# Two-stage transformer with neighbourhood, differential, latent and grouped attention plus gating

A Trainium2 kernel in raw Bass, and a series of changes to it. Each change is traced through the code, then its result is given.

The kernel runs two layers of a first block, with neighbourhood, differential and latent attention merged through gates and followed by a feed-forward part, and then two layers of a second block with attention and spatial gating. The sync engine streams weight pieces into a ring of three raw slots; the Scalar engine writes a high part of each piece to one of four split slots, and the Vector engine writes the low part. The Tensor engine multiplies and transposes into eight PSUM banks, which Scalar and Vector evict into `m.proj`, `m.gate` and the operand buffers, while Pool computes reciprocal roots and loads small parameters. Every engine has its own program, and hand-counted semaphores order each producer before its readers and each reader before the next overwrite.

## The inputs

The reference program's inputs, by name, type and shape:

~~~text
x: float32 [1, 256, 1024]
ln_in_g: float32 [1024]
ln_in_b: float32 [1024]
w_in: float32 [2, 1024, 6816]
b_gate: float32 [2, 3072]
na_rpb: float32 [2, 8, 15, 31]
diff_lambda: float32 [2, 4, 64]
diff_subln_g: float32 [2, 128]
mla_q_norm_g: float32 [2, 384]
mla_kv_norm_g: float32 [2, 256]
w_mla_qb: float32 [2, 384, 768]
w_mla_kvb: float32 [2, 256, 1024]
w_branch: float32 [2, 3, 512, 1024]
w_out: float32 [2, 1024, 1024]
ln1_g: float32 [2, 1024]
ln1_b: float32 [2, 1024]
w_ffn_in: float32 [2, 1024, 5632]
w_ffn_out: float32 [2, 2816, 1024]
ln2_g: float32 [2, 1024]
ln2_b: float32 [2, 1024]
attn_norm_g_2: float32 [2, 1024]
w_in_2: float32 [2, 1024, 1792]
q_norm_g_2: float32 [2, 64]
k_norm_g_2: float32 [2, 64]
sg_norm_g_2: float32 [2, 8, 64]
sg_w_2: float32 [2, 8, 128, 128]
sg_b_2: float32 [2, 8, 128]
attn_out_g_2: float32 [2, 512]
sg_out_g_2: float32 [2, 512]
w_o_2: float32 [2, 1024, 1024]
ffn_norm_g_2: float32 [2, 1024]
w_up_2: float32 [2, 1024, 5632]
conv_w_2: float32 [2, 3, 5632]
conv_b_2: float32 [2, 5632]
w_down_2: float32 [2, 2816, 1024]
~~~

## The kernel

This version passes the check below. Parts that the changes do not touch are left out, as marked.

~~~python
from contextlib import ExitStack
from collections import defaultdict, namedtuple
from itertools import chain
import math
import concourse.bass as bass
from concourse import mybir
F32 = mybir.dt.float32
F32R = mybir.dt.float32r
BF16 = mybir.dt.bfloat16
ALU = mybir.AluOpType
ACT = mybir.ActivationFunctionType
AX = mybir.AxisListType
P = 128
S = 256
D = 1024
DEPTH = 2
RING = 3
SPLIT = 4
PIECE = 2048
FF = 2816
FC = 256
NSTEP = FF // FC
NA_W, DIFF_W = 1536, 1536
MLA_Q, MLA_KV, MLA_R = 384, 256, 32
MLA_COL = NA_W + DIFF_W
PROJ = MLA_COL + MLA_Q + MLA_KV + MLA_R
D_IN = PROJ + 3 * D
IN2 = 1792
ALPHA = (2 * DEPTH) ** 0.25
LN_EPS, RMS_EPS = 1e-5, 1e-6
C = NA_W
SBUF = (
# ... lines 33 to 35 left out
    ("proj", [P, 2, PROJ], F32), ("gate", [P, 2, 2 * D], F32), ("vec", [P, 2 * D], F32),
    ("rpb", [P, 8, 2, S], F32), ("qk", [P, 2, 2 * S], F32), ("prob", [P, 4, 2, S], F32),
    ("probT", [P, 2, 2 * S], F32), ("ident", [P, P], F32),
    ("rope", [P, 2, 112], F32), ("half", [P, 16], F32), ("small", [P, 64], F32),
    ("bn", [P, 2, 2, 6], F32), ("mv", [P, 2, 2], F32), ("rs", [P, 8, 2], F32), ("ri", [P, 8, 2], F32),
    ("negm", [P, 4, 2, 2], F32), ("pcol", [P, 32], F32), ("lamc", [P, 2], F32),
)
SEMS = (
    "raw0", "raw1", "raw2",
    "w_hi", "w_lo", "w_used",
    "th0_sum",
    "free0", "free1", "free2",
    "x_in", "par", "vec", "lay", "gate_b", "gate_b2", "ln_in", "ffn_in", "stored",
    "init",
    "dve_step", "act_step", "pool_step",
    "moments", "moments2", "rstd",
    "normed",
    "turned", "turn_hi", "turn_lo",
    "gate_tanh", "merged",
    "rotated", "subln", "lam", "lam_exp",
    "qk_turned", "qk_out", "scored", "negm", "exped", "p_turned", "p_out", "mixed", "heads_out",
    "probs_in", "probs_turned", "probs_out", "heads_mixed", "pairs_mixed", "pair_hi", "pair_out",
    "latent_out", "k_out",
    "up_in", "hidden", "h_turned", "h_hi", "h_lo", "x_sum",
    "proj_out", "sg_in", "sg_mixed", "sg_added", "sg_out", "conv_up", "conv_in", "conv_sum", "conv_tanh", "conv_out",
)
Sems = namedtuple("Sems", SEMS)
Tensors = namedtuple("Tensors", [n for n, _, _ in SBUF] + ["ps", "down", "cw", "sgw", "brow"])
Kernel = namedtuple("Kernel", "nc t out m s raws free size first after call bank halves seen")
class Count(defaultdict):
    def __init__(self):
        super().__init__(int)
    def up(self, name, n=1):
        self[name] += n
        return self[name]
def ffn_names(b, L):
    seq = [((b, L, "up", 0), (PIECE, PIECE))]
    for c in range(1, NSTEP):
        seq += [((b, L, "up", c), (PIECE, PIECE)), ((b, L, "dn", c - 1), (PIECE,))]
    return seq + [((b, L, "dn", NSTEP - 1), (PIECE,))]
# ... lines 76 to 97 left out
def spread(ap, shape, axis=1):
    return ap.unsqueeze(axis).broadcast_to(shape)
def build(nc, t, out):
# ... lines 101 to 104 left out
    with ExitStack() as ctx:
        sb = [ctx.enter_context(nc.sbuf_tensor(name, shape, dt)) for name, shape, dt in SBUF]
        ps = ctx.enter_context(nc.psum_tensor("ps", [P, 8, 512], F32))
# ... lines 108 to 112 left out
        s = Sems(*[ctx.enter_context(nc.semaphore(name)) for name in SEMS])
# ... lines 114 to 120 left out
def sync_program(k):
# ... lines 122 to 150 left out
    def load_rows(w, sizes):
        wv = w.rearrange("(k p) n -> p k n", p=P)
        kt = 0
        for kts in sizes:
            load_piece(wv[:, kt:kt + kts, :], kts, D)
            kt += kts
    def load_parameters(L):
        for dst, src in ((m.pcol[:, 0:16], t["pcol2"][L]), (m.sgw, t["sgw"][L]),
                         (m.brow, t["brow2"][L:L + 1, :].broadcast_to([P, D + 640]))):
            SP.dma_start(dst, src).then_inc(s.par, 16)
    def out_of_psum(name):
        for th in range(2):
            bank, nth = k.bank[name, th]
            SP.wait_ge(k.free[bank], nth)
    SP.dma_start(m.x[:], t["x"][0].rearrange("(h p) c -> p h c", p=P)).then_inc(s.x_in, 16)
    for dst, src in ((m.ident[:], t["ident"]), (m.rope[:], t["rope"].rearrange("(h p) c -> p h c", p=P))):
        SP.dma_start(dst, src).then_inc(s.par, 16)
    for L in range(DEPTH):
        w1 = t["w_in"][L].rearrange("(k p) n -> p k n", p=P)
        def load_cols(c0, width):
            for kt in (0, 4):
                load_piece(w1[:, kt:kt + 4, c0:c0 + width], 4, width)
        def load_block(w, kts, c0, width):
            load_piece(w.rearrange("(k p) n -> p k n", p=P)[:, kts[0]:kts[1], c0:c0 + width], kts[1] - kts[0], width)
        def load_gates(i):
            for j in range(2):
                load_cols(PROJ + i * D + j * 512, 512)
        def load_branch(i):
            for j in range(2):
                load_block(t["w_branch"][L, i], (0, 4), j * 512, 512)
# ... lines 181 to 229 left out
def pool_program(k):
    PO, t, m, s = k.nc.gpsimd, k.t, k.m, k.s
    n = Count()
    def rsqrt(sem, dst, hv, mul, eps):
        PO.wait_ge(sem, n.up(sem.name))
        PO.tensor_scalar(dst, dst, mul, eps, ALU.mult, ALU.add).then_inc(s.pool_step, 1)
        PO.wait_ge(s.pool_step, n.up("step"))
        PO.tensor_tensor(dst, dst, hv, ALU.pow).then_inc(s.rstd, 1)
    def rsqrt_moment(th):
        PO.wait_ge(s.moments, n.up("moments"))
        dst = m.small[:, th:th + 1]
        PO.tensor_scalar(dst, m.mv[:, th, 1:2], 1.0, LN_EPS, ALU.mult, ALU.add).then_inc(s.pool_step, 1)
        PO.wait_ge(s.pool_step, n.up("step"))
        PO.tensor_tensor(dst, dst, m.half[:, 0:1], ALU.pow).then_inc(s.rstd, 1)
    def rows(o, w):
        return m.small[:, o:o + w], m.half[:, 0:w]
    PO.wait_ge(s.init, 1)
    for th in range(2):
        rsqrt_moment(th)
    def load_bias(L):
        PO.dma_start(m.rpb[:], t["rpb"][L]).then_inc(s.lay, 16)
    load_bias(0)
    for L in range(DEPTH):
        PO.dma_start(m.pcol[:, 0:6], t["pcol1"][L]).then_inc(s.lay, 16)
        PO.dma_start(m.lamc[:], t["lamc"][L:L + 1, :].broadcast_to([P, 2])).then_inc(s.lay, 16)
        PO.dma_start(m.gate[:, 0, 0:256], t["lam"][L:L + 1, :].broadcast_to([P, 256])).then_inc(s.lay, 16)
        PO.wait_ge(s.lay, 64 * (L + 1))
        PO.wait_ge(s.normed, 8 * L + 4)
        PO.dma_start(m.vec[:], t["b_gate"][L:L + 1, 0:2 * D].broadcast_to([P, 2 * D])).then_inc(s.gate_b, 16)
        rsqrt(s.moments, *rows(24, 2), 1.0 / MLA_Q, RMS_EPS)
        rsqrt(s.moments, *rows(26, 2), 1.0 / MLA_KV, RMS_EPS)
        rsqrt(s.moments, *rows(16, 8), 1.0 / P, RMS_EPS)
        if L + 1 < DEPTH:
            PO.wait_ge(s.negm, 24 * L + 8)
            load_bias(L + 1)
        for i in range(2):
            for th in range(2):
                rsqrt_moment(th)
    for L in range(DEPTH):
        for th in range(2):
            rsqrt(s.moments2, *rows(th, 1), 1.0 / D, RMS_EPS)
        PO.wait_ge(s.moments2, n.up("moments2"))
        ssq = m.small[:, 32:52].rearrange("p (t h) -> p t h", t=2)
        PO.tensor_scalar(ssq, ssq, 1.0 / 64, RMS_EPS, ALU.mult, ALU.add).then_inc(s.pool_step, 1)
        PO.wait_ge(s.pool_step, n.up("step"))
        PO.tensor_tensor(ssq[:, 0, :], ssq[:, 0, :], m.half[:, 0:10], ALU.pow)
        PO.tensor_tensor(ssq[:, 1, :], ssq[:, 1, :], m.half[:, 0:10], ALU.pow).then_inc(s.rstd, 1)
        rsqrt(s.moments2, *rows(0, 16), 1.0 / 64, RMS_EPS)
        rsqrt(s.moments2, *rows(26, 2), 1.0 / 512, RMS_EPS)
# ... lines 279 to 281 left out
def tensor_program(k):
# ... lines 283 to 285 left out
    def gemm(name, kts, outs, width, stat, first=True, last=True, kt0=0, toff=0, turn=None, ths=(0, 1)):
# ... lines 287 to 292 left out
        for th in ths:
            kt = kt0
            if turn:
                PE.wait_ge(s.turn_lo, n["turn_lo"])
            for i, c in enumerate(kts):
                hi, lo = views[i]
# ... lines 299 to 317 left out
    def wide(banks, width):
        return lambda th: [ps[:, banks[th], 0:width]]
    def narrow(th):
        return [ps[:, 4 + 2 * th + b, :] for b in range(2)]
    xT, aT, bT = (m.xTh, m.xTl), (m.aTh, m.aTl), (m.bTh, m.bTl)
    def x_cols(kt, th):
        return m.x[:, th, kt * P:(kt + 1) * P]
    def gate_cols(kt, th):
        return m.gate[:, th, kt * P:(kt + 1) * P]
    def turn_quarter(src, th, n4):
        bank = ps[:, 4 + 2 * th + n4, :].rearrange("p (k s) -> p k s", k=4)
        for kt in range(4):
            mm = PE.transpose(bank[:, kt, :], src(4 * n4 + kt, th), m.ident[:])
        mm.then_inc(s.turned, 1)
        return n.up("turn_lo")
    def turn_normed(src):
        def turn(th):
            for n4 in range(2):
                PE.wait_ge(s.normed, n.up("normed"))
                turn_quarter(src, th, n4)
        return turn
    def turn_blocks(src, nkt, bank0):
        for b in range((nkt + 1) // 2):
            bank = ps[:, bank0 + b, :].rearrange("p (k s) -> p k s", k=2)
            for kt in range(2 * b, min(2 * b + 2, nkt)):
                for th in range(2):
                    mm = PE.transpose(bank[:, kt % 2, th * P:(th + 1) * P], src(kt, th), m.ident[:])
            mm.then_inc(s.turned, 1)
    def half(name, th, kts, width, stat, toff=0, before=None):
        i0, b = k.first[name], n.up("halves") % 3
        if used[b]:
            PE.wait_ge(k.free[b], used[b])
        used[b] += 1
        k.bank[name, th] = (b, used[b])
# ... lines 352 to 374 left out
    def chunk(name, kts, width, stat, toff=0, before=None):
        return chain(*[half(name, th, kts, width, stat, toff, before) for th in range(2)])
    def mark(point):
        k.seen[point] = (n["pieces"], len(k.halves))
    def out_of_psum(name):
        for th in range(2):
            bank, nth = k.bank[name, th]
            PE.wait_ge(k.free[bank], nth)
    def filler(stage, steps, share):
        def fill(*point, rest=False):
# ... lines 385 to 392 left out
    def turn_pair(g0, g, q, kk):
        if g0 + g:
            PE.wait_ge(s.qk_out, g0 + g)
        for j, c in enumerate((q, kk)):
            for th in range(2):
                mm = PE.transpose(ps[:, 6, j * S + th * P:j * S + (th + 1) * P], m.proj[:, th, c:c + P], m.ident[:])
        mm.then_inc(s.qk_turned, 1)
# ... lines 400 to 488 left out
        def up(c, turn=None, ths=(0, 1)):
            gemm((b, L, "up", c), (4, 4), wide((0, 1), 2 * FC), 2 * FC, xT, turn=turn, ths=ths)
        def down(c, ths=(0, 1)):
            if 0 in ths:
                PE.wait_ge(s.h_lo, n.up("h_lo"))
            gemm((b, L, "dn", c), (2,), narrow, 512, aT, first=c == 0, last=c == NSTEP - 1, ths=ths)
# ... lines 495 to 521 left out
    for L in range(DEPTH):
        def cols(*name):
            return chunk((1, L, *name), (4, 4), 512, xT)
        def branch(i, j, stat, before=None):
            return chunk((1, L, "b", i, j), (4,), 512, stat, before=before)
        turn = turn_normed(x_cols)
        turn(0)
        def x_ready(th, kt):
            if kt == 0:
                PE.wait_ge(s.turn_lo, n["turn_lo"])
        def x_ready_turn(th, kt):
            if kt == 4:
                turn(1)
# ... lines 535 to 571 left out
        def latent_ready(th, kt):
            if (th, kt) == (0, 0):
                PE.wait_ge(s.turn_lo, latents)
        def pairs_ready(m0):
            def ready(th, kt):
                if th == 0:
                    PE.wait_ge(s.pair_out, m0 + kt + 1)
            return ready
# ... lines 580 to 621 left out
        def diff_ready(th, kt):
            if (th, kt) == (0, 0):
                PE.wait_ge(s.turn_lo, diff)
        g0, h0 = n.up("groups", 8) - 8, n.up("heads", 8) - 8
        p0, m0 = n.up("probs", 8) - 8, n.up("pairs", 4) - 4
        steps = [cols("g", 1, 1)] + [branch(1, j, bT, diff_ready) for j in range(2)] + [cols("g", 2, j) for j in range(2)]
        fill = filler((1, L, "ml"), chain(*steps), 1700)
        def turn_latent(h):
            PE.wait_ge(s.qk_out, g0 + h)
            for j, c in enumerate((96 * h, 768 + 96 * h)):
                for th in range(2):
                    mm = PE.transpose(ps[0:96, 6, j * S + th * P:j * S + (th + 1) * P], m.proj[:, th, c:c + 96], m.ident[:])
            mm.then_inc(s.qk_turned, 1)
# ... lines 635 to 637 left out
        turn_latent(1)
        PE.wait_ge(s.turn_lo, diff)
        for g in range(5):
            if g < 4:
# ... lines 642 to 665 left out
        def turn_merged(th, n4):
            PE.wait_ge(s.merged, 4 * L + 2 * n4 + th + 1)
            return turn_quarter(gate_cols, th, n4)
        def half_way(th, kt):
            if (th, kt) == (1, 0):
                mark((1, L, "w", 1))
                turned.append(turn_merged(0, 0))
# ... lines 673 to 678 left out
        def merged_ready(th, kt):
            if (th, kt) == (0, 0):
                PE.wait_ge(s.turn_lo, turned[0])
            if (th, kt) == (0, 4):
                turned.append(turn_merged(1, 1))
                PE.wait_ge(s.turn_lo, turned[2])
            if (th, kt) == (1, 0):
                PE.wait_ge(s.turn_lo, turned[3])
        def x_turn(th, kt):
            if kt == 4:
                turn(0)
# ... lines 690 to 700 left out
        for b in range(3):
            PE.wait_ge(k.free[b], used[b])
        ffn(1, L, turn_normed(x_cols), h_turn, lambda: PE.wait_ge(s.hidden, n["hidden"]), False)
    for L in range(DEPTH):
# ... lines 705 to 732 left out
        n.up("turn_lo", 8)
        PE.wait_ge(s.turn_lo, n["turn_lo"])
        PE.wait_ge(s.p_out, n["rows"])
        gemm((2, L, "wo", 0), (2, 2), narrow, 512, xT, last=False)
# ... lines 737 to 748 left out
def scalar_program(k):
    AC, t, m, s = k.nc.scalar, k.t, k.m, k.s
    ps = m.ps
    n = Count()
    def split_to(pieces):
        while n["split"] < min(pieces, len(k.size)):
            i = n.up("split") - 1
            slot, w = i % RING, k.size[i]
            AC.wait_ge(k.raws[slot], 32 * (i // RING + 1))
            if i >= SPLIT:
                AC.wait_ge(s.w_used, i - SPLIT + 1)
            AC.activation(m.whi[:, i % SPLIT, 0:w], m.raw[:, slot, 0:w], ACT.Copy).then_inc(s.w_hi, 1)
    def split(times=1):
        split_to(n["split"] + times)
    def turn_hi_quarter(th, n4, scale=1.0):
        AC.wait_ge(s.turned, n.up("turned"))
        AC.activation(m.xTh[:, 4 * n4:4 * n4 + 4, th * P:(th + 1) * P],
                      ps[:, 4 + 2 * th + n4, :].rearrange("p (k s) -> p k s", k=4), ACT.Copy,
                      scale=scale).then_inc(s.turn_hi, 1)
    def turn_hi(th):
        for n4 in range(2):
            turn_hi_quarter(th, n4)
    def wait_sum(name, th):
        if th:
            AC.wait_ge(s.w_used, k.after[name])
        else:
            AC.wait_ge(s.th0_sum, k.call[name])
    def evict(name, th):
        L, kind = name[1:3]
        bank, nth = k.bank[name, th]
        o, free = ps[:, bank, :], k.free[bank]
        if kind in ("n", "d"):
            c0 = name[3] * 512 + (C if kind == "d" else 0)
            wait_sum(name, th)
            scale = 0.125 if name[2:] == ("n", 0) else 1.0
            AC.activation(m.proj[:, th, c0:c0 + 512], o, ACT.Copy, scale=scale).then_inc(free, 1)
        if kind in ("lq", "lkv"):
            c0, width, rank, col = (MLA_COL, MLA_Q, MLA_Q, 24) if kind == "lq" else (MLA_COL + MLA_Q, MLA_KV + MLA_R, MLA_KV, 26)
            wait_sum(name, th)
            q = AC.activation(m.gate[:, th, 512:512 + rank], o[:, 0:rank], ACT.Square, accum_out=m.small[:, col + th:col + th + 1])
            if th:
                q.then_inc(s.moments, 1)
            AC.activation(m.proj[:, th, c0:c0 + width], o[:, 0:width], ACT.Copy).then_inc(free, 1)
        if kind == "g":
            g = m.gate[:, th, (name[3] > 0) * D + name[4] * 512:(name[3] > 0) * D + name[4] * 512 + 512]
            AC.wait_ge(free, nth)
            AC.activation(g, g, ACT.Tanh, scale=0.5).then_inc(s.gate_tanh, 1)
        if kind == "q":
            wait_sum(name, th)
            AC.activation(m.proj[:, th, name[3] * 384:name[3] * 384 + 384], o[:, 0:384], ACT.Copy).then_inc(free, 1)
        if kind == "kv":
            c0 = 768 + name[3] * 384
            wait_sum(name, th)
            AC.activation(m.proj[:, th, c0:c0 + 384].rearrange("p (h e) -> p h e", e=96)[:, :, 0:64],
                          o.rearrange("p (h e) -> p h e", e=P)[:, :, 0:64], ACT.Copy).then_inc(s.k_out, 1)
    def catch(*point):
        pieces, halves = k.seen[point]
        for name, th in k.halves[n["halves"]:halves]:
            evict(name, th)
        n["halves"] = halves
        split_to(pieces + SPLIT)
    def exp_pair(h0, p_free, g, scale, biased=False):
        for h in (2 * g, 2 * g + 1):
            AC.wait_ge(s.negm, h0 + h + 1)
# ... lines 813 to 819 left out
    def probs_out(p0, i, m_free):
        AC.wait_ge(s.probs_turned, p0 + i + 1)
        if m_free > 0:
            AC.wait_ge(s.pairs_mixed, m_free)
        AC.activation(m.probT[:, i % 2, :], ps[:, 5, :], ACT.Copy).then_inc(s.probs_out, 1)
    def pair_hi(m0, g):
        AC.wait_ge(s.pairs_mixed, m0 + g + 1)
        AC.activation(m.aTh[:, g, :], ps[:, 7, (g % 2) * S:(g % 2 + 1) * S], ACT.Copy).then_inc(s.pair_hi, 1)
    def blocks_hi(dst, nkt, bank0, koff=0, gain=None):
        for b in range((nkt + 1) // 2):
# ... lines 830 to 832 left out
            if gain is None:
                AC.activation(dst[:, koff + 2 * b:koff + 2 * b + len(kts), :], bank[:, 0:len(kts), :],
                              ACT.Copy).then_inc(s.turn_hi, 1)
            else:
                for kt in kts:
                    AC.activation(dst[:, koff + kt, :], bank[:, kt % 2, :], ACT.Copy, scale=gain(kt)).then_inc(s.turn_hi, 1)
    def attention(scale, step, heads=8):
        h0, r0 = n.up("heads", heads) - heads, n.up("rows", heads) - heads
        for i in range(heads + 3):
# ... lines 842 to 851 left out
            if 2 <= i <= heads + 1:
                AC.wait_ge(s.p_turned, r0 + i - 1)
                AC.activation(m.probT[:, i % 2, :], ps[:, 4, :], ACT.Copy).then_inc(s.p_out, 1)
    def sum_squares(dst, src, col):
        return AC.activation(dst, src, ACT.Square, accum_out=m.small[:, col:col + 1])
# ... lines 857 to 860 left out
    for L in range(DEPTH):
# ... lines 862 to 891 left out
        for g in range(5):
# ... lines 893 to 898 left out
            if g:
                AC.wait_ge(s.heads_mixed, n.up("diff"))
                AC.activation(m.proj[:, :, C + 1024 + P * (g - 1):C + 1024 + P * g],
                              ps[:, 7, (g - 1) % 2 * S:((g - 1) % 2 + 1) * S].rearrange("p (t d) -> p t d", t=2),
                              ACT.Copy).then_inc(s.heads_out, 1)
            catch(1, L, "df", g, 3)
        catch(1, L, "df", 5, 0)
# ... lines 906 to 933 left out
        def up_in(c):
            AC.wait_ge(s.w_used, k.after[1, L, "up", c])
            if n["h_turned"]:
                AC.wait_ge(s.h_turned, n["h_turned"])
            AC.activation(m.gate[:, :, 0:FC], ps[:, 0:2, 0:FC], ACT.Tanh, scale=0.5).then_inc(s.up_in, 1)
        def up_in_half(c, th):
            if th:
# ... lines 941 to 945 left out
        def h_hi(t=slice(0, S)):
            AC.wait_ge(s.h_turned, n.up("h_turned"))
            AC.activation(m.aTh[:, 0:2, t], ps[:, 2, :].rearrange("p (k s) -> p k s", k=2)[:, :, t], ACT.Copy).then_inc(s.h_hi, 1)
# ... lines 949 to 964 left out
    def squares(o, src):
        sum_squares(m.proj[:, 0, IN2:IN2 + 512], src(0), o)
        sum_squares(m.proj[:, 1, IN2:IN2 + 512], src(1), o + 1).then_inc(s.moments2, 1)
    for L in range(DEPTH):
# ... lines 969 to 977 left out
        def project(j, c0, width, banks, func):
            AC.wait_ge(s.w_used, k.after[2, L, "in", j])
            AC.activation(m.proj[:, :, c0:c0 + width], ps[:, banks:banks + 2, 0:width], func).then_inc(s.proj_out, 1)
# ... lines 981 to 989 left out
        def sg_step(i):
            if i == 6:
                AC.wait_ge(s.sg_added, 2 * L + 2)
                squares(26, lambda th: m.proj[:, th, 1280:1792])
# ... lines 994 to 1006 left out
        def up_in2(c):
            AC.wait_ge(s.w_used, k.after[2, L, "up", c])
            AC.wait_ge(s.h_turned, n["h_turned"])
            AC.activation(up4, ps[:, 0:2, :], ACT.Copy).then_inc(s.conv_up, 1)
        def conv_in(c, product, middle=lambda: None):
            AC.wait_ge(s.h_turned, n.up("h_turned"))
# ... lines 1013 to 1019 left out
            AC.wait_ge(s.conv_sum, n.up("conv"))
            AC.activation(act2, conv[:, 0:2, :], ACT.Tanh, scale=0.5).then_inc(s.conv_tanh, 1)
            AC.wait_ge(s.conv_out, n["conv"])
            AC.wait_ge(s.w_used, product)
            AC.activation(m.aTh[:, 0:2, :], act2, ACT.Copy).then_inc(s.h_hi, 1)
        turn_hi(0)
        split(2)
# ... lines 1027 to 1040 left out
def vector_program(k):
# ... lines 1042 to 1044 left out
    def then(i):
        i.then_inc(s.dve_step, 1)
        DV.wait_ge(s.dve_step, n.up("step"))
    def split_to(pieces):
        while n["split"] < min(pieces, len(k.size)):
            i = n.up("split") - 1
            slot, w = i % RING, k.size[i]
            DV.wait_ge(s.w_hi, i + 1)
            DV.tensor_tensor(m.wlo[:, i % SPLIT, 0:w], m.raw[:, slot, 0:w], m.whi[:, i % SPLIT, 0:w].bitcast(F32),
                             ALU.subtract).then_inc(s.w_lo, 1)
    def split(times=1):
        split_to(n["split"] + times)
    def stats(th, n4):
        b = DV.bn_stats(m.bn[:, th, n4, :], m.x[:, th, n4 * 512:n4 * 512 + 512])
        if n4:
            then(b)
            DV.bn_aggr(m.mv[:, th, :], m.bn[:, th, :, :].rearrange("p a b -> p (a b)")).then_inc(s.moments, 1)
    def apply(th):
        DV.wait_ge(s.rstd, n.up("rstd"))
        for n4 in range(2):
            c = slice(n4 * 512, n4 * 512 + 512)
            then(DV.scalar_tensor_tensor(out=m.x[:, th, c], in0=m.x[:, th, c], scalar=m.mv[:, th, 0:1], in1=m.vec[:, c],
                                         op0=ALU.subtract, op1=ALU.mult))
            DV.scalar_tensor_tensor(out=m.x[:, th, c], in0=m.x[:, th, c], scalar=m.small[:, th:th + 1],
                                    in1=m.vec[:, D + n4 * 512:D + n4 * 512 + 512], op0=ALU.mult,
                                    op1=ALU.add).then_inc(s.normed, 1)
    def turn_lo_quarter(th, n4, scale=1.0):
        h = m.xTh[:, 4 * n4:4 * n4 + 4, th * P:(th + 1) * P]
        DV.wait_ge(s.turn_hi, n.up("turn_hi"))
        DV.scalar_tensor_tensor(out=m.xTl[:, 4 * n4:4 * n4 + 4, th * P:(th + 1) * P],
                                in0=ps[:, 4 + 2 * th + n4, :].rearrange("p (k s) -> p k s", k=4), scalar=scale,
                                in1=h.bitcast(F32), op0=ALU.mult, op1=ALU.subtract).then_inc(s.turn_lo, 1)
    def turn_lo(th):
        for n4 in range(2):
            turn_lo_quarter(th, n4)
    def wait_sum(name, th):
        if th:
            DV.wait_ge(s.w_used, k.after[name])
        else:
            DV.wait_ge(s.th0_sum, k.call[name])
    def out_of_psum(name):
        for th in range(2):
            bank, nth = k.bank[name, th]
            DV.wait_ge(k.free[bank], nth)
    def evict(name, th):
        L, kind = name[1:3]
# ... lines 1091 to 1096 left out
        if kind == "g":
# ... lines 1098 to 1103 left out
            wait_sum(name, th)
            DV.tensor_tensor(m.gate[:, th, c0:c0 + 512], o, m.vec[:, v0:v0 + 512], ALU.add).then_inc(free, 1)
        if kind == "kv":
            c0 = 1536 + name[3] * 256
            DV.wait_ge(s.k_out, n.up("k_out"))
            DV.tensor_copy(m.proj[:, th, c0:c0 + 256].rearrange("p (h e) -> p h e", e=64),
                           o.rearrange("p (h e) -> p h e", e=P)[:, :, 64:128]).then_inc(free, 1)
        if kind == "b":
            i, j = name[3:5]
            g = m.gate[:, th, (i > 0) * D + j * 512:(i > 0) * D + j * 512 + 512]
            wait_sum(name, th)
            DV.wait_ge(s.gate_tanh, 12 * L + 4 * i + 2 * j + th + 1)
            DV.scalar_tensor_tensor(out=g, in0=g, scalar=1.0, in1=o, op0=ALU.add, op1=ALU.mult).then_inc(free, 1)
            if i:
                both = m.gate[:, th, j * 512:j * 512 + 512]
                DV.wait_ge(free, nth)
                add = DV.tensor_tensor(both, both, g, ALU.add)
                if i == 2:
                    add.then_inc(s.merged, 1)
        if kind == "w":
            x = m.x[:, th, name[3] * 512:name[3] * 512 + 512]
            wait_sum(name, th)
            DV.scalar_tensor_tensor(out=x, in0=x, scalar=ALPHA, in1=o, op0=ALU.mult, op1=ALU.add).then_inc(free, 1)
            DV.wait_ge(free, nth)
            stats(th, name[3])
    def catch(*point):
        pieces, halves = k.seen[point]
        for name, th in k.halves[n["halves"]:halves]:
            evict(name, th)
        n["halves"] = halves
        split_to(pieces + SPLIT)
    def rotate_diff(L):
        rows = m.proj[:, :, C:C + 1024].rearrange("p t (h d) -> p t h d", d=64)
        tq = [m.gate[:, :, D + i * P:D + (i + 1) * P].rearrange("p t (h d) -> p t h d", h=16) for i in range(2)]
        for j in range(2):
            out_of_psum((1, L, "d", j))
        rotate(rows[:, :, :, 0:8], rows[:, :, :, 8:16], spread(m.rope[:, :, 0:8], [P, 2, 16, 8], 2),
               spread(m.rope[:, :, 8:16], [P, 2, 16, 8], 2), tq[0], tq[1]).then_inc(s.rotated, 1)
# ... lines 1142 to 1145 left out
            for th in range(2):
                y = m.proj[:, th, col:col + wd]
                a = DV.tensor_scalar(y, y, m.small[:, o + th:o + th + 1], None, ALU.mult)
            a.then_inc(s.latent_out, 1)
    def qk_out(rows, buf):
        DV.wait_ge(s.qk_turned, n.up("groups"))
        DV.tensor_copy(m.qk[0:rows, buf, :], ps[0:rows, 6, :]).then_inc(s.qk_out, 1)
    def maxima(h0, g, scale):
        for h in (2 * g, 2 * g + 1):
            DV.wait_ge(s.scored, h0 + h + 1)
            then(DV.tensor_reduce(m.negm[:, h % 4, 0, :], ps[:, 3 + h % 2, :].rearrange("p (t s) -> p t s", t=2), AX.X, ALU.max))
            DV.tensor_scalar(m.negm[:, h % 4, 1, :], m.negm[:, h % 4, 0, :], -scale, None, ALU.mult).then_inc(s.negm, 1)
    def biased_maxima(h0, p0, g):
        for h in (2 * g, 2 * g + 1):
            DV.wait_ge(s.scored, h0 + h + 1)
            if p0 + 2 * g - 2 > 0:
                DV.wait_ge(s.probs_turned, p0 + 2 * g - 2)
            for th in range(2):
                b = DV.tensor_tensor_reduce(m.prob[:, h % 4, th, :], ps[:, 3 + h % 2, th * S:(th + 1) * S], m.rpb[:, h, th, :], 1.0,
                                            -3e38, ALU.add, ALU.max, m.negm[:, h % 4, 0, th:th + 1])
            then(b)
            DV.tensor_scalar(m.negm[:, h % 4, 1, :], m.negm[:, h % 4, 0, :], -1.0, None, ALU.mult).then_inc(s.negm, 1)
    def normalise_pair(h0, g):
        DV.wait_ge(s.exped, h0 + 2 * g + 2)
        then(DV.reciprocal(m.ri[:, 2 * g:2 * g + 2, :], m.rs[:, 2 * g:2 * g + 2, :]))
        for h in (2 * g, 2 * g + 1):
            for th in range(2):
                p = m.prob[:, h % 4, th, :]
                a = DV.tensor_scalar(p, p, m.ri[:, h, th:th + 1], None, ALU.mult)
            a.then_inc(s.probs_in, 1)
    def subtract_pair(h0, g):
        DV.wait_ge(s.exped, h0 + 2 * g + 2)
        then(DV.reciprocal(m.ri[:, 2 * g:2 * g + 2, :], m.rs[:, 2 * g:2 * g + 2, :]))
        then(DV.tensor_scalar(m.ri[:, 2 * g + 1, :], m.ri[:, 2 * g + 1, :], m.small[:, 8:9], None, ALU.mult))
        p1, p2 = m.prob[:, 2 * g % 4], m.prob[:, (2 * g + 1) % 4]
        for th in range(2):
            a = DV.tensor_scalar(p2[:, th, :], p2[:, th, :], m.ri[:, 2 * g + 1, th:th + 1], None, ALU.mult)
# ... lines 1183 to 1187 left out
    def pair_lo(g):
        DV.wait_ge(s.pair_hi, n.up("pair_hi"))
        DV.tensor_tensor(m.aTl[:, g, :], ps[:, 7, (g % 2) * S:(g % 2 + 1) * S], m.aTh[:, g, :].bitcast(F32),
                         ALU.subtract).then_inc(s.pair_out, 1)
    def blocks_lo(lo, hi, nkt, bank0, koff=0, gain=None):
        for b in range((nkt + 1) // 2):
            kts = range(2 * b, min(2 * b + 2, nkt))
            bank = ps[:, bank0 + b, :].rearrange("p (k s) -> p k s", k=2)
            if gain is None:
                sl = slice(koff + 2 * b, koff + 2 * b + len(kts))
                DV.wait_ge(s.turn_hi, n.up("turn_hi"))
                DV.tensor_tensor(lo[:, sl, :], bank[:, 0:len(kts), :], hi[:, sl, :].bitcast(F32),
                                 ALU.subtract).then_inc(s.turn_lo, 1)
            else:
                DV.wait_ge(s.turn_hi, n.up("turn_hi", len(kts)))
                for kt in kts:
                    DV.scalar_tensor_tensor(out=lo[:, koff + kt, :], in0=bank[:, kt % 2, :], scalar=gain(kt),
                                            in1=hi[:, koff + kt, :].bitcast(F32), op0=ALU.mult,
                                            op1=ALU.subtract).then_inc(s.turn_lo, 1)
    def rotate(x1, x2, c, sn, tmp1, tmp2):
        DV.tensor_tensor(tmp1, x1, sn, ALU.mult)
# ... lines 1209 to 1212 left out
        return DV.tensor_tensor(x2, x2, tmp1, ALU.add)
    def attention(pair, dk, scale, step, heads=8):
        per = 2 if pair else 1
        w = P if pair else dk
        g0, h0 = n.up("groups", heads // per) - heads // per, n.up("heads", heads) - heads
        n.up("rows", heads)
        def qk_out(g):
            DV.wait_ge(s.qk_turned, g0 + g + 1)
            DV.tensor_copy(m.qk[0:w, g % 2, :], ps[0:w, 3, :]).then_inc(s.qk_out, 1)
        qk_out(0)
        for i in range(heads + 3):
            if i < heads:
# ... lines 1225 to 1231 left out
                then(DV.tensor_reduce(m.negm[:, i % 3, 0, :], bank, AX.X, ALU.max))
                DV.tensor_scalar(m.negm[:, i % 3, 1, :], m.negm[:, i % 3, 0, :], -scale, None, ALU.mult).then_inc(s.negm, 1)
            step(i)
    def normalise():
        DV.wait_ge(s.mixed, n["rows"])
        then(DV.reciprocal(m.ri[:], m.rs[:]))
        for th in range(2):
            a = DV.tensor_tensor(m.proj[:, th, 0:512].rearrange("p (h d) -> p h d", h=8),
                                 ps[:, 6 + th, 0:512].rearrange("p (h d) -> p h d", h=8),
                                 m.ri[:, :, th].unsqueeze(2).broadcast_to([P, 8, 64]), ALU.mult)
        a.then_inc(s.heads_out, 1)
    DV.memset(m.half[:], -0.5).then_inc(s.init, 1)
    DV.wait_ge(s.x_in, 16)
    for th in range(2):
        for n4 in range(2):
            stats(th, n4)
    DV.wait_ge(s.vec, 32)
    apply(0)
    for L in range(DEPTH):
        n0 = k.first[1, L, "n", 0]
        split_to(n0 + 2)
        turn_lo(0)
        apply(1)
        split_to(n0 + SPLIT)
        turn_lo(1)
        catch(1, L, "n", 0)
        catch(1, L, "n", 1)
        lv = m.gate[:, 0, 0:256].rearrange("p (a b d) -> p a b d", a=2, b=2)
        lp = m.gate[:, 1, 0:128].rearrange("p (a d) -> p a d", a=2)
        DV.wait_ge(s.lay, 64 * (L + 1))
        then(DV.tensor_tensor(lp, lv[:, :, 0, :], lv[:, :, 1, :], ALU.mult))
        DV.tensor_reduce(m.small[:, 4:6], lp, AX.X, ALU.add).then_inc(s.lam, 1)
        catch(1, L, "n", 2)
        catch(1, L, "n", 3)
        h0, p0 = n.up("heads", 8) - 8, n.up("probs", 8) - 8
        qk_out(P, 0)
        catch(1, L, "na", 0, 0)
        for g in range(5):
            if g:
                normalise_pair(h0, g - 1)
            if g < 4:
                biased_maxima(h0, p0, g)
            if g < 3:
                qk_out(P, (g + 1) % 2)
            catch(1, L, "na", g, 1)
            if g == 1:
                DV.wait_ge(s.lam_exp, L + 1)
                then(DV.scalar_tensor_tensor(out=m.small[:, 8:9], in0=m.small[:, 6:7], scalar=-1.0, in1=m.small[:, 7:8],
                                             op0=ALU.mult, op1=ALU.add))
                DV.tensor_tensor(m.small[:, 8:9], m.small[:, 8:9], m.lamc[:, 0:1], ALU.subtract)
                then(DV.tensor_tensor(m.pcol[:, 6:7], m.pcol[:, 5:6], m.lamc[:, 1:2], ALU.mult))
            catch(1, L, "na", g, 2)
            catch(1, L, "na", g, 3)
            if g:
                pair_lo(g - 1)
        catch(1, L, "na", 5, 0)
# ... lines 1288 to 1309 left out
        then(DV.tensor_tensor(sq, y, y, ALU.mult))
        DV.tensor_reduce(ss, sq, AX.X, ALU.add).then_inc(s.moments, 1)
        catch(1, L, "ml", "pre", 4)
        qf = m.proj[:, :, 0:768].rearrange("p t (h e) -> p t h e", e=96)
# ... lines 1314 to 1362 left out
        def add_down(th, name):
# ... lines 1364 to 1367 left out
            DV.scalar_tensor_tensor(out=m.x[:, th], in0=m.x[:, th], scalar=ALPHA, in1=m.down[:, th], op0=ALU.mult,
                                    op1=ALU.add).then_inc(s.x_sum, 1)
            DV.wait_ge(s.x_sum, n.up("x_sum"))
        hid = m.gate[:, :, 0:FC]
        def hidden():
            DV.wait_ge(s.up_in, n.up("up_in"))
            then(DV.scalar_tensor_tensor(out=hid, in0=hid, scalar=1.0, in1=ps[:, 0:2, 0:FC], op0=ALU.add, op1=ALU.mult))
            DV.scalar_tensor_tensor(out=hid, in0=hid, scalar=0.5, in1=ps[:, 0:2, FC:2 * FC], op0=ALU.mult,
                                    op1=ALU.mult).then_inc(s.hidden, 1)
        def hidden_half(th):
            h = m.gate[:, th, 0:FC]
            DV.wait_ge(s.up_in, n.up("up_in"))
            then(DV.scalar_tensor_tensor(out=h, in0=h, scalar=1.0, in1=ps[:, th, 0:FC], op0=ALU.add, op1=ALU.mult))
            DV.scalar_tensor_tensor(out=h, in0=h, scalar=0.5, in1=ps[:, th, FC:2 * FC], op0=ALU.mult,
                                    op1=ALU.mult).then_inc(s.hidden, 1)
        def h_lo(t=slice(0, S)):
            DV.wait_ge(s.h_hi, n.up("h_hi"))
            DV.tensor_tensor(m.aTl[:, 0:2, t], ps[:, 2, :].rearrange("p (k s) -> p k s", k=2)[:, :, t],
                             m.aTh[:, 0:2, t].bitcast(F32), ALU.subtract).then_inc(s.h_lo, 1)
# ... lines 1387 to 1419 left out
    def rms_scale(dst, src, o):
        DV.wait_ge(s.rstd, n.up("rstd"))
        for th in range(2):
            a = DV.tensor_scalar(dst(th), src(th), m.small[:, o + th:o + th + 1], None, ALU.mult)
        a.then_inc(s.sg_out, 1)
    for L in range(DEPTH):
        i0 = k.first[2, L, "in", 0]
        split_to(i0 + 1)
        DV.wait_ge(s.par, 32 + 48 * (L + 1))
        rms_x(m.brow[:, 0:D], 0)
        turn_lo(0)
        split_to(i0 + 2)
        turn_lo(1)
        split_to(i0 + 7)
        y = m.proj[:, :, 0:640]
        yh = y.rearrange("p t (h d) -> p t h d", d=64)
        sq = m.gate[:, :, 0:640].rearrange("p t (h d) -> p t h d", d=64)
        ssq = m.small[:, 32:52].rearrange("p (t h) -> p t h", t=2)
        DV.wait_ge(s.proj_out, 4 * L + 2)
        then(DV.tensor_tensor(sq, yh, yh, ALU.mult))
        DV.tensor_reduce(ssq, sq, AX.X, ALU.add).then_inc(s.moments2, 1)
        split()
        DV.wait_ge(s.rstd, n.up("rstd"))
        for th in range(2):
            a = DV.tensor_tensor(yh[:, th], yh[:, th], ssq[:, th, :].unsqueeze(2).broadcast_to([P, 10, 64]), ALU.mult)
        then(a)
        for th in range(2):
            DV.tensor_tensor(yh[:, th, 0:8], yh[:, th, 0:8], spread(m.brow[:, D:D + 64], [P, 8, 64]), ALU.mult)
            a = DV.tensor_tensor(yh[:, th, 8:10], yh[:, th, 8:10], spread(m.brow[:, D + 64:D + 128], [P, 2, 64]), ALU.mult)
        then(a)
        def rotate_half(th):
            r4 = y[:, th, :].rearrange("p (h a z d) -> p h a z d", a=2, z=2, d=16)
            c4 = m.rope[:, th, 48:80].rearrange("p (a d) -> p a d", a=2)
            s4 = m.rope[:, th, 80:112].rearrange("p (a d) -> p a d", a=2)
            tq = [m.gate[:, th, i * 320:(i + 1) * 320].rearrange("p (h a d) -> p h a d", h=10, a=2) for i in (0, 1)]
            rotate(r4[:, :, :, 0, :], r4[:, :, :, 1, :], spread(c4, [P, 10, 2, 16]), spread(s4, [P, 10, 2, 16]),
                   tq[0], tq[1]).then_inc(s.rotated, 1)
        split()
        rotate_half(0)
        split()
        rotate_half(1)
        split()
        u, v = m.proj[:, :, 768:1280], m.proj[:, :, 1280:1792]
        vh = v.rearrange("p t (h d) -> p t h d", d=64)
        sv = m.gate[:, :, 1280:1792].rearrange("p t (h d) -> p t h d", d=64)
        ssv = m.small[:, 0:16].rearrange("p (t h) -> p t h", t=2)
        def sg_add(g):
            mixed = ps[:, 5, :].rearrange("p (h t d) -> p t h d", h=4, t=2)
            DV.wait_ge(s.sg_mixed, 2 * L + 1 + g)
            for th in range(2):
                a = DV.tensor_tensor(vh[:, th, 4 * g:4 * g + 4], mixed[:, th],
                                     m.pcol[:, 8 + 4 * g:12 + 4 * g].unsqueeze(2).broadcast_to([P, 4, 64]), ALU.add)
            return a
        def sg_step(i):
            if i == 1:
                DV.wait_ge(s.proj_out, 4 * L + 4)
                then(DV.tensor_tensor(sv, vh, vh, ALU.mult))
                DV.tensor_reduce(ssv, sv, AX.X, ALU.add).then_inc(s.moments2, 1)
            if i == 3:
                DV.wait_ge(s.rstd, n.up("rstd"))
                for th in range(2):
                    a = DV.tensor_tensor(vh[:, th], vh[:, th], ssv[:, th, :].unsqueeze(2).broadcast_to([P, 8, 64]), ALU.mult)
                then(a)
                DV.tensor_tensor(v, v, spread(m.brow[:, D + 128:D + 640], [P, 2, 512]), ALU.mult).then_inc(s.sg_in, 1)
            if i == 4:
                sg_add(0).then_inc(s.sg_added, 1)
            if i == 5:
                then(sg_add(1))
                DV.tensor_tensor(v, v, u, ALU.mult).then_inc(s.sg_added, 1)
            if i == 6:
                rms_scale(lambda th: m.gate[:, th, 512:1024], lambda th: m.proj[:, th, 1280:1792], 26)
        attention(False, 64, 0.125, sg_step)
        normalise()
        rms_scale(lambda th: m.gate[:, th, 0:512], lambda th: m.proj[:, th, 0:512], 24)
        blocks_lo(m.xTl, m.xTh, 4, 2, koff=4, gain=lambda kt: m.pcol[:, 4 + kt:5 + kt])
        blocks_lo(m.xTl, m.xTh, 4, 0, gain=lambda kt: m.pcol[:, kt:kt + 1])
        split(2)
        def add_down(th, name):
            if th:
                DV.wait_ge(s.w_used, k.after[name])
            else:
                DV.wait_ge(s.th0_sum, k.call[name])
            DV.tensor_tensor(m.x[:, th], m.x[:, th], m.down[:, th], ALU.add).then_inc(s.x_sum, 1)
            n.up("x_sum")
        for th in range(2):
# ... lines 1505 to 1539 left out
def constants():
# ... lines 1541 to 1543 left out
    def cs(half, theta):
        f = np.exp(-math.log(theta) * np.arange(half, dtype=np.float32) / half).astype(np.float32)
        a = (s * f[None, :]).astype(np.float32)
        return [np.cos(a), np.sin(a)]
# ... lines 1548 to 1553 left out
    return {"ident": ident, "rope": rope, "lamc": lamc}
def rpb_rows(rpb):
    import numpy as np
    q = np.arange(64)
# ... lines 1558 to 1566 left out
    def cols(a):
        return a.reshape(DEPTH, -1, P).transpose(0, 2, 1)
# ... lines 1569 to 1575 left out
    def one_more(a):
        return np.concatenate([a, np.zeros_like(a[:1])], 0)
# ... lines 1578 to 1588 left out
def kernel(**inputs):
# ... lines 1590 to 1594 left out
    t = {k[3:]: nc.dram_tensor(k, v.shape, F32, kind="ExternalInput").ap() for k, v in arrays.items()}
    out = nc.dram_tensor("out_0", (1, S, D), F32, kind="ExternalOutput").ap()
# ... lines 1597 to 1600 left out
~~~

## The check

Each version is built for the chip and then run in the instruction-level simulator with its race detector on. The run must end, and the outputs must be finite and agree with the reference within bounds. A version can fail by a data race (a PSUM bank conflict among them), a semaphore race, a deadlock, NaN or inf, wrong values, a read of memory that it has not written, or a refusal by the build. The simulator fills memory that was never written with NaN and refuses most reads of bytes that still belong to an earlier tile.

## Change 1, to the kernel above

~~~diff
--- before.py
+++ after.py
@@ -51,7 +51,7 @@
     "moments", "moments2", "rstd",
     "normed",
     "turned", "turn_hi", "turn_lo",
-    "gate_tanh", "merged",
+    "bias8", "gate_tanh", "merged",
     "rotated", "subln", "lam", "lam_exp",
     "qk_turned", "qk_out", "scored", "negm", "exped", "p_turned", "p_out", "mixed", "heads_out",
     "probs_in", "probs_turned", "probs_out", "heads_mixed", "pairs_mixed", "pair_hi", "pair_out",
@@ -254,6 +254,7 @@
         PO.dma_start(m.lamc[:], t["lamc"][L:L + 1, :].broadcast_to([P, 2])).then_inc(s.lay, 16)
         PO.dma_start(m.gate[:, 0, 0:256], t["lam"][L:L + 1, :].broadcast_to([P, 256])).then_inc(s.lay, 16)
         PO.wait_ge(s.lay, 64 * (L + 1))
+        PO.tensor_scalar(m.rpb[:], m.rpb[:], 8.0, None, ALU.mult).then_inc(s.bias8, 1)
         PO.wait_ge(s.normed, 8 * L + 4)
         PO.dma_start(m.vec[:], t["b_gate"][L:L + 1, 0:2 * D].broadcast_to([P, 2 * D])).then_inc(s.gate_b, 16)
         rsqrt(s.moments, *rows(24, 2), 1.0 / MLA_Q, RMS_EPS)
@@ -780,8 +781,7 @@
         if kind in ("n", "d"):
             c0 = name[3] * 512 + (C if kind == "d" else 0)
             wait_sum(name, th)
-            scale = 0.125 if name[2:] == ("n", 0) else 1.0
-            AC.activation(m.proj[:, th, c0:c0 + 512], o, ACT.Copy, scale=scale).then_inc(free, 1)
+            AC.activation(m.proj[:, th, c0:c0 + 512], o, ACT.Copy).then_inc(free, 1)
         if kind in ("lq", "lkv"):
             c0, width, rank, col = (MLA_COL, MLA_Q, MLA_Q, 24) if kind == "lq" else (MLA_COL + MLA_Q, MLA_KV + MLA_R, MLA_KV, 26)
             wait_sum(name, th)
@@ -1161,7 +1161,7 @@
             if p0 + 2 * g - 2 > 0:
                 DV.wait_ge(s.probs_turned, p0 + 2 * g - 2)
             for th in range(2):
-                b = DV.tensor_tensor_reduce(m.prob[:, h % 4, th, :], ps[:, 3 + h % 2, th * S:(th + 1) * S], m.rpb[:, h, th, :], 1.0,
+                b = DV.tensor_tensor_reduce(m.prob[:, h % 4, th, :], ps[:, 3 + h % 2, th * S:(th + 1) * S], m.rpb[:, h, th, :], 0.125,
                                             -3e38, ALU.add, ALU.max, m.negm[:, h % 4, 0, th:th + 1])
             then(b)
             DV.tensor_scalar(m.negm[:, h % 4, 1, :], m.negm[:, h % 4, 0, :], -1.0, None, ALU.mult).then_inc(s.negm, 1)
@@ -1266,6 +1266,7 @@
         h0, p0 = n.up("heads", 8) - 8, n.up("probs", 8) - 8
         qk_out(P, 0)
         catch(1, L, "na", 0, 0)
+        DV.wait_ge(s.bias8, L + 1)
         for g in range(5):
             if g:
                 normalise_pair(h0, g - 1)
~~~

The change evicts the first "n" block unscaled, multiplies `m.rpb` by 8 on Pool under a new semaphore `bias8`, and passes 0.125 to the reduce in `biased_maxima`. Two things are to be checked: whether 0.125 multiplies the sum of score and bias before `m.prob` and `m.negm` are written, and whether the multiply of `m.rpb` is ordered after its load and before its readers.

`biased_maxima` hands `tensor_tensor_reduce` two tensors, the scalar 0.125, a seed and `ALU.add, ALU.max`. The scalar multiplies the result of the add, and that product goes to `m.prob` and into the maximum in `m.negm`. Each "n" block is 512 columns wide, so block 0 is the eight 64-wide query heads, the only block that carried 0.125. Unscaled queries give a score s, and the bias arrives as 8b: (s + 8b) × 0.125 = s/8 + b. Both factors are powers of two, so rounding is unchanged, and the logits keep their size for `m.negm` and its -1.0.

Four of a layer's Pool DMAs add 64 to `lay`, and `load_bias` is one of them. `PO.wait_ge(s.lay, 64 * (L + 1))` stands ahead of the multiply, whose completion raises `bias8` to L + 1. Vector waits for that count before its loop over `g`, hence before any read. The overwrite by `load_bias(L + 1)` waits for `negm` at 24 * L + 8, raised after the eighth head's reads. In layer 0, Pool's waits ahead of the multiply are `init`, two moments, its own steps and its own DMAs. In layer 1 the added waits are for events of layer 0 and Pool's own DMAs, and those events come before Vector's second `bias8` wait, so no circle forms.

Verdict: it passes the check.

Result: the version passed the check.

## Change 2, on top of change 1

~~~diff
--- before.py
+++ after.py
@@ -1266,7 +1266,6 @@
         h0, p0 = n.up("heads", 8) - 8, n.up("probs", 8) - 8
         qk_out(P, 0)
         catch(1, L, "na", 0, 0)
-        DV.wait_ge(s.bias8, L + 1)
         for g in range(5):
             if g:
                 normalise_pair(h0, g - 1)
~~~

The change removes the Vector engine's wait on `bias8` ahead of the neighbourhood attention loop, leaving Pool's multiply of `m.rpb` and its increment in place. Two things are to be checked: whether another semaphore that Vector waits on orders that multiply before the reads in `biased_maxima`, and whether the `s.lay` wait Vector already makes covers the last write of `m.rpb`.

Pool's `PO.tensor_scalar(m.rpb[:], m.rpb[:], 8.0, None, ALU.mult)` carries one update, `bias8`, and the diff removes the wait for it. Vector's `rstd` waits in `apply(0)` and `apply(1)` answer to the two `rsqrt_moment` calls ahead of Pool's layer loop, before the multiply. After it Pool issues the `gate_b` DMA, and its next `rstd` needs `moments` at 3. The Trainium skill's GPSIMD Engine Reference says that an instruction's completion gates what waits on its semaphore and does not hold back the next Pool instruction, so the issue of that DMA vouches for nothing here, and no printed wait ahead of the read asks for that later `rstd`. `scored`, which `biased_maxima` waits for, speaks for the PSUM operand.

`DV.wait_ge(s.lay, 64 * (L + 1))` counts four DMAs of 16, the load of `m.rpb` among them. The multiply comes later: Pool starts it after waiting for the same count. At 64 both engines are therefore released, Pool to rewrite 8 × 2 × 256 = 4096 floats per partition, Vector on its way to read `m.rpb[:, h, th, :]` for head 0 of layer 0.

Nothing orders that read after that write. An early read takes b in place of 8b, so a chip is exposed too: this is a data race on `m.rpb`.

Verdict: it fails with a data race.

Result: the version failed with a data race.

~~~text
RaceCondition: Single-core race (core 0)
READ(rpb) without proper synchronization with prior op WRITE(rpb) which is Pool instruction #14, but this READ is only synchronized with Pool instructions through #9.
Prior Instruction I-8686 :  PL TensorScalarPtr wait:S[lay]>=64 out=[dt.float32@rpb_set:[[4096, 128], [1, 4096]]] in=[dt.float32@rpb_set:[[4096, 128], [1, 4096]], 8] op0=AluOpType.mult reverse0=False op1=AluOpType.bypass reverse1=False apply_transpose=False is_tensor_scalar_addr=False is_scalar_tensor_tensor=False is_tensor_tensor_scan=False negate_second_output=False  update:S[bias8]++1
[cut]
~~~

## Change 3, on top of change 1

~~~diff
--- before.py
+++ after.py
@@ -1161,7 +1161,7 @@
             if p0 + 2 * g - 2 > 0:
                 DV.wait_ge(s.probs_turned, p0 + 2 * g - 2)
             for th in range(2):
-                b = DV.tensor_tensor_reduce(m.prob[:, h % 4, th, :], ps[:, 3 + h % 2, th * S:(th + 1) * S], m.rpb[:, h, th, :], 0.125,
+                b = DV.tensor_tensor_reduce(m.prob[:, h % 4, th, :], ps[:, 3 + h % 2, th * S:(th + 1) * S], m.rpb[:, h, th, :], 1.0,
                                             -3e38, ALU.add, ALU.max, m.negm[:, h % 4, 0, th:th + 1])
             then(b)
             DV.tensor_scalar(m.negm[:, h % 4, 1, :], m.negm[:, h % 4, 0, :], -1.0, None, ALU.mult).then_inc(s.negm, 1)
~~~

The change passes 1.0 instead of 0.125 to the `tensor_tensor_reduce` in `biased_maxima`, while `m.rpb` stays multiplied by 8 and the "n" blocks stay evicted unscaled. Two things are to be checked: whether the logits written to `m.prob` carry the factor of one eighth that the reference applies, and whether `m.negm` and `exp_pair` use the same scale as those logits.

In the version it starts from, Scalar evicts the query block with a plain `ACT.Copy`, and Pool turns each bias b into 8b. The queries then pass through `turn_pair`, a transpose, and Vector's `qk_out`, a `tensor_copy`; neither applies a factor. The PSUM operand of `biased_maxima` is thus the raw score s. With the scalar at 1.0, `m.prob` receives s + 8b, which is 8 × (s/8 + b). For 64-wide heads the wanted logit is l = s/8 + b, so every stored logit is 8l.

`m.negm` is the maximum of those same sums times -1.0, which is -8 × max(l), so it agrees in size with `m.prob`. The diff leaves `exp_pair` alone, and it now works on 8l and its maximum: exp(8(l - max)). Subtracting the matching maximum keeps this finite.

`normalise_pair` only multiplies by the reciprocal of the row sum, which cannot undo a factor inside the exponent. Two logits one apart should weigh 2.7 to 1 and now weigh about 2981 to 1. The neighbourhood heads of both first-block layers collapse towards their largest logit, and the output takes wrong values.

Verdict: it gives wrong values.

Result: the version gave wrong values.

~~~text
output 0 (1, 256, 1024): relative error 4.322e-01 (under 2e-2 is asked for); farthest at (0, 22, 830): -1.3357181549072266 for 3.7564103603363037
~~~
